# A change to a kernel

A Trainium2 kernel in raw Bass. Each change is traced through the code before it is run; then its result is given, and at the end why.

## The inputs

From the reference program:

~~~python
D_MODEL = 1024
BATCH = 1
SEQ = 512
DEPTH = 1
D_MIX = D_MODEL
SB_HEAD_DIM = 64
D_SB = D_MIX // 2
SB_HEADS = D_SB // SB_HEAD_DIM
BLOCK_Q = 128
D_LRU = D_MIX // 4
LRU_BLOCKS = 4
LRU_BLOCK = D_LRU // LRU_BLOCKS
LRU_CONV_WIDTH = 4
LRU_C = 8.0
D_CONF = D_MIX // 4
CONF_CONV_WIDTH = 31
D_IN = 3 * D_SB + 2 * D_LRU + 2 * D_CONF
N_GROUPS = 4
EXPERTS_PER_GROUP = 8
N_EXPERTS = N_GROUPS * EXPERTS_PER_GROUP
TOP_K_FINE = 2
D_EXPERT = D_MODEL // 2
MOE_BLOCK = 256
EPS = 1e-6
CTX_LEN = 256
GRID_W = 64
MIX_W = D_MODEL
F_W = MIX_W // 2
F_GROUPS = 4
F_GROUP_W = F_W // F_GROUPS
DN_W = MIX_W - F_W
DN_HEADS = 4
DK = DN_W // DN_HEADS
DV = DN_W // DN_HEADS
QK_W = DN_HEADS * DK
V_W = DN_HEADS * DV
CONV_CH = 2 * QK_W + V_W
W_IN = F_W + CONV_CH + V_W + 4 * DN_HEADS
CONV_K = 3
CHUNK = 64
N_EXPERTS_2 = N_GROUPS * EXPERTS_PER_GROUP
TOP_K = 2
D_EXPERT_2 = D_MODEL // 2
MOE_BLOCK_2 = 128
_drawn_inputs = setup_inputs
def setup_inputs(seed=0):
    out = dict(first_inputs(seed))
    for name, value in second_inputs(seed + 1).items():
        if name != "x":
            out[name + "_2"] = value
    return out
def setup_inputs(seed=0):
    import zlib
    import numpy as np
    out = dict(_drawn_inputs(seed))
    spreads = {}
    factors = {'lru_ba': 8.0,
     'lru_bx': 6.032,
     'conf_ln_b': 3.786,
     'conf_pw_b': 2.976,
     'ctx_2': 8.0,
     'c_ctx_2': 8.0,
     'b_mod_2': 6.599,
     'norm1_g_2': 8.0,
     'onorm_g_2': 8.0,
     'norm2_g_2': 8.0,
     'b_group_2': 8.0,
     'b_router_2': 8.0,
     'final_g_2': 2.84}
    for name, (base, spread) in spreads.items():
        noise = np.random.default_rng([zlib.crc32(name.encode()), seed]).standard_normal(out[name].shape)
        drawn = base * np.exp(spread * noise) if base else spread * noise
        out[name] = jnp.asarray(drawn.astype(out[name].dtype))
    for name, factor in factors.items():
        out[name] = (out[name] * factor).astype(out[name].dtype)
    return out
~~~

## The kernel

This version passes the check below. Parts that the changes do not touch are left out, as marked.

~~~python
from contextlib import ExitStack
import concourse.bass as bass
from concourse import mybir
ALU = mybir.AluOpType
ACT = mybir.ActivationFunctionType
F32 = mybir.dt.float32
I32 = mybir.dt.int32
U32 = mybir.dt.uint32
AX = mybir.AxisListType.X
P = 128
T = 512
D = 1024
KD = D // P
TT = T // P
# ... lines 15 to 22 left out
CAP = 64
NOV = 2 * T // CAP - 1
FIXED = 3
TWICE = 6
BLOCKS = [[(p, 0) for p in range(NE)], []]
# ... lines 28 to 33 left out
NB = [len(b) for b in BLOCKS]
BASE = [0, NB[0]]
LASTB = [{p: n for n, (p, _) in enumerate(b)} for b in BLOCKS]
FIRSTB = [{p: n for n, (p, _) in reversed(list(enumerate(b)))} for b in BLOCKS]
NBLK = [n + NOV for n in NB]
# ... lines 39 to 45 left out
LN_EXP = "natural_log_exp_and_others"
# ... lines 47 to 63 left out
class Banks:
    def __init__(self, banks, full, free):
        self.banks, self.full, self.free, self.names = banks, full, free, []
    def deal(self, pe, name):
        n = len(self.names)
        if n >= len(self.banks):
            pe.wait_ge(self.free, n - len(self.banks) + 1)
        self.names.append(name)
        return self.banks[n % len(self.banks)]
# ... lines 73 to 76 left out
def build(nc, a, out):
    with ExitStack() as ctx:
# ... lines 79 to 81 left out
        def S(name):
            if name not in sems:
                sems[name] = ctx.enter_context(nc.semaphore(name))
            return sems[name]
# ... lines 86 to 88 left out
        arena = sb("arena", [P, 6 * UNIT])
# ... lines 90 to 93 left out
        smallf = sb("smallf", [P, 740])
        smalli = sb("smalli", [P, 144 + NOV + 1 + NE], I32)
        psum = [ctx.enter_context(nc.psum_tensor(f"bank{i}", [P, 512], F32)) for i in range(8)]
        modd = dram("modd", (2, 6 * D))
# ... lines 98 to 105 left out
        def area(slot, at, n):
            o = slot * UNIT + at
            return arena[:, o:o + n]
        def chunks(ap, w):
            return ap.rearrange("p (c n) -> p c n", n=w)
        def bc(ap, axis, shape):
            return ap.unsqueeze(axis).to_broadcast(shape)
        taken = [0]
        def small(n):
            o = taken[0]
            taken[0] += n
            assert taken[0] <= 740
            return smallf[:, o:o + n]
        eps, one, gq8, lam8, lamt = small(1), small(1), small(1), small(2), small(4)
        ssq, rstd, cs = small(4), small(4), small(2 * KD)
        mAn, mBn, mAp, mBp = small(KD), small(KD), small(KD), small(KD)
        aX, aC = small(KD), small(KD)
# ... lines 123 to 129 stand in the diff
        homes_any = smalli[:, 54:108]
        stage = smalli[0:CAP, 108:110]
        stage_y = smalli[:, 110:112]
        idx8 = chunks(smalli[:, 112:144].bitcast(U32), 8)
        ovt = smalli[0:1, 144:144 + NOV + 1]
        ordt = smalli[0:1, 144 + NOV + 1:144 + NOV + 1 + NE]
        V = Banks(psum[0:4], S("full_v"), S("free_v"))
# ... lines 137 to 151 left out
        second = [cols(a["w_in_2"], n) for n in (2, 1, 3, 0, 4)]
# ... lines 153 to 160 left out
        def unit(u, rows=KD):
# ... lines 162 to 173 left out
        NBUF = 9
        SPOT = [0, 1, 2, 3, 4, 6, 7, 5, 8]
        ARENA = [0, 3, 2]
        def home(m, j, p):
            i = STREAM[m].index((j, p))
            rows = 4 if j == 2 else KD
# ... lines 180 to 182 left out
            if spot < RING:
                sem, count = landed(U_MOE[1] + spot)
                return unit(U_MOE[1] + spot, rows), (sem, count + 16 * turn)
            sem, earlier = ((S("ctx_in"), 1), (S("ctx_w"), 2), (S("held"), 0))[spot - RING]
            return area(ARENA[spot - RING], 0, UNIT).rearrange("p (c n) -> p c n", c=rows), (sem, 16 * (earlier + turn + 1))
# ... lines 188 to 225 left out
        x_tok = chunks(area(1, 0, 4096), D)
# ... lines 227 to 233 left out
        ys = [area(5, 1536 + 512 * i, 512) for i in range(2)]
        GU, XT, Y, HT = psum[0:4]
# ... lines 236 to 254 left out
        at_block = [chunks(area(4, 3072, 2 * TT * (n + 1)), n + 1) for n in NBLK]
        from_block = [chunks(area(4, 1536, 2 * TT * (n + 1)), n + 1) for n in NBLK]
        over = area(4, 256, NE * (T // CAP - 1)).rearrange("p (e j) -> p e j", e=NE)
        in_place = chunks(area(4, 2048, 2 * TT * CAP), CAP)
        place = route(2 * TT)
# ... lines 260 to 267 stand in the diff
        csq = chunks(area(3, 2048, 2048), CTX)
        kc = chunks(area(3, 2048, 1024), CTX)
        Kc = area(3, 3072, 1024).rearrange("p (t h n) -> p t h n", t=TC, h=4)
        Vc = area(0, 0, 1024).rearrange("p (t h n) -> p t h n", t=TC, h=4)
# ... lines 272 to 325 left out
        def positive(eng, sem, val):
            if not isinstance(val, int) or val > 0:
                eng.wait_ge(sem, val)
        def settle(eng, sem, val):
            if isinstance(val, int):
                if val > 0:
                    eng.wait_ge(sem, val)
            else:
                eng.wait_ge(sem, val)
                eng.sem_inc(S(f"passed_{eng.engine.name}"), 1)
        block = ctx.enter_context(nc.Block())
        @block.tensor
        def _(pe):
# ... lines 339 to 363 left out
            def context():
# ... lines 365 to 370 left out
                for k in range(KD):
                    r = 64 * (k % 2)
                    mm = pe.matmul(b[r:r + 16, 0:CTX], gw[:, k, :], hTc[:, k, :], start=(k < 2), stop=(k >= KD - 2),
                                   skip_group_check=True)
# ... lines 375 to 584 left out
            def scores(h):
# ... lines 586 to 589 left out
                for c in (0, 1, 3, 2):
                    pe.matmul(zpart(z, c), qk[r:r + HD, 4 + h // 2, P * c:P * c + P],
                              qk[r:r + HD, h // 2, P * c:T], start=(c != 3), stop=False,
                              skip_group_check=True)
                for c in range(4):
                    mm = pe.matmul(zpart(z, c)[:, 0:P], M["ident"], far, start=False, stop=True,
                                   skip_group_check=True)
                mm.then_inc(S("z_ready"), 1)
            def decays(h):
                z = zbanks[h % 2]
                pe.wait_ge(S("sp_raw"), 3 * (h + 1))
                for c in range(4):
                    for c2 in range(c, 4):
                        mm = pe.matmul(zpart(z, c)[:, P * (c2 - c):], M["nge"] if c2 == c else M["nones"],
                                       kpart(spb[h % 2], c2), start=False, stop=(c2 == 3),
                                       skip_group_check=True)
# ... lines 606 to 689 left out
            def experts(m):
                n0, last = BASE[m], NB[m] - 1
# ... lines 692 to 697 left out
                def gate_up(n):
# ... lines 699 to 704 left out
                    for c in range(KD):
                        x = xTs[u][:, CAP * c:CAP * c + CAP]
                        pe.matmul(GU[0:CAP, :], x, wg_[:, c, :], start=(c == 0), stop=(c == KD - 1),
                                  skip_group_check=True)
                        mm = pe.matmul(GU[CAP:2 * CAP, :], x, wu_[:, c, :], start=(c == 0), stop=(c == KD - 1),
                                       skip_group_check=True)
                    mm.then_inc(S("gu_done"), 1)
                def down(n):
# ... lines 713 to 718 left out
                    for c in range(4):
                        x = hTs[u][:, CAP * c:CAP * c + CAP]
                        pe.matmul(Y[0:CAP, :], x, wd_[:, c, 0:512], start=(c == 0), stop=(c == 3),
                                  skip_group_check=True)
                        mm = pe.matmul(Y[CAP:2 * CAP, :], x, wd_[:, c, 512:1024], start=(c == 0), stop=(c == 3),
                                       skip_group_check=True)
# ... lines 725 to 747 left out
                beyond_y = S(f"beyond_y{m}")
                for name in ("y_taken", "h_done", "xs_ready", "hts_ready"):
                    pe.wait_ge(S(name), n0 + last + 1)
                pe.sem_inc(beyond_y, 2)
                baton = S(f"beyond{m}")
                pe.wait_ge(S("routed"), m + 1)
                n_over = pe.value_load(ovt[0:1, NOV:NOV + 1], min_val=0, max_val=NOV)
                with nc.tensor.Fori(0, (NOV + 1) // 2) as i:
                    for q in range(2):
                        with pe.If(n_over > i * 2 + q):
# ... lines 758 to 764 left out
                            mm.then_inc(baton, 1)
                            settle(pe, S(f"beyond_w{m}{q}"), (i + 1) * 48)
                            settle(pe, baton, at + 3)
                            for c in range(KD):
                                x = xTs[0][:, CAP * c:CAP * c + CAP]
                                pe.matmul(GU[0:CAP, :], x, wg_[:, c, :], start=(c == 0), stop=(c == KD - 1),
                                          skip_group_check=True)
                                mm = pe.matmul(GU[CAP:2 * CAP, :], x, wu_[:, c, :], start=(c == 0),
                                               stop=(c == KD - 1), skip_group_check=True)
                            mm.then_inc(baton, 1)
# ... lines 775 to 778 left out
                            mm.then_inc(baton, 1)
                            settle(pe, baton, at + 8)
                            for c in range(4):
                                x = hTs[0][:, CAP * c:CAP * c + CAP]
                                pe.matmul(Y[0:CAP, :], x, wd_[:, c, 0:512], start=(c == 0), stop=(c == 3),
                                          skip_group_check=True)
                                mm = pe.matmul(Y[CAP:2 * CAP, :], x, wd_[:, c, 512:1024], start=(c == 0),
                                               stop=(c == 3), skip_group_check=True)
                            mm.then_inc(beyond_y, 1)
                            settle(pe, baton, at + 9)
            def moe(m):
# ... lines 790 to 815 left out
                for c in range(2 * TT):
                    mm = pe.matmul(b[0:CAP, 0:NBLK[m] + 1], in_place[:, c, :], from_block[m][:, c, :],
                                   start=(c == 0), stop=(c == 2 * TT - 1))
                mm.then_inc(V.full, 1)
                b = V.deal(pe, f"spots{m}")
                pe.wait_ge(S("placed"), 2 * m + 2)
                for c in range(2 * TT):
                    for r in (0, CAP):
# ... lines 824 to 829 stand in the diff
            pe.wait_ge(CS.free, len(CS.names))
            for t in range(TT):
                pe.wait_ge(S("xn2"), t + 1)
                for half in range(2):
                    b = C.deal(pe, f"turnX{t}{half}")
                    for j in range(4):
                        mm = pe.transpose(hd(b, j), xn2[:, t, P * (4 * half + j):P * (4 * half + j) + P], M["ident"])
# ... lines 837 to 839 left out
            for k in range(KD):
                r = 64 * (k % 2)
                mm = pe.matmul(b[r:r + 16, :], gw[:, k, :], hT0[:, k, :], start=(k < 2), stop=(k >= KD - 2),
                               skip_group_check=True)
# ... lines 844 to 948 left out
            def fourier(g):
# ... lines 950 to 954 left out
                for odd, (c0, s0, s1) in enumerate(BINS):
                    for s in (2 * odd, 2 * odd + 1):
                        pe.matmul(b[:, c0:s0], AB[:, s, g, 0:P], w[:, s, 0:s0 - c0], start=(s == 0), stop=(s % 2 == 1),
                                  skip_group_check=True)
# ... lines 959 to 1004 left out
            for n in range(2):
                w = use(U_OUT2 + n)
                banks = {t: None if n else V.deal(pe, f"outB0{t}") for t in TORDER}
                def part(t, ks):
                    if n:
                        banks[t] = V.deal(pe, f"outB1{t}")
                    for k in ks:
                        y = y2f[:, k, P * t:P * t + P] if k < 4 else y2o[:, k - 4, P * t:P * t + P]
                        mm = pe.matmul(banks[t][:, :], y, w[:, k, :], start=(k == 0), stop=(k == KD - 1),
                                       skip_group_check=True)
# ... lines 1015 to 1030 left out
        def _(sp):
# ... lines 1032 to 1040 left out
            def load_e(m, i, e=None):
# ... lines 1042 to 1045 left out
                    sp.wait_ge(*used_by[U_MOE[0] + i - RING])
                elif i >= NBUF:
                    sp.wait_ge(*spent(m, *STREAM[m][i - NBUF]))
                elif SPOT[i] < RING:
# ... lines 1050 to 1059 stand in the diff
                if plain[u] is None:
                    sp.sem_inc(landed(u)[0], 16)
                    return
                rows = plain[u].shape[1]
                sp.dma_start(unit(u, rows), plain[u]).then_inc(landed(u)[0], 16)
# ... lines 1065 to 1088 left out
            sp.dma_start(x_tok, a["x"].rearrange("(t p) d -> p t d", p=P)).then_inc(S("x_again"), 16)
            def experts(m):
# ... lines 1091 to 1109 left out
                    sp.wait_ge(S("ordered"), 1)
                expert = {}
                for i in range(NBUF if m else RING, len(STREAM[m])):
                    j, p = STREAM[m][i]
# ... lines 1114 to 1119 stand in the diff
                with nc.sync.Fori(0, (NOV + 1) // 2) as i:
                    for q in range(2):
                        with sp.If(n_over > i * 2 + q):
                            settle(sp, beyond_y, i * 2 + (q + 1))
                            e = sp.value_load(ovt[0:1, bass.ds(i * 2 + q, 1)], min_val=0, max_val=NE - 1)
                            for j, w in enumerate(expert_weights[m]):
                                src = w[bass.ds(e, 1)].rearrange("e p c n -> (e p) c n")
# ... lines 1127 to 1130 left out
            for q in range(2):
                sp.wait_ge(S(f"stored{q}"), 16 * (NB[0] // 2))
# ... lines 1133 to 1138 left out
            sp.dma_start(x2d.rearrange("(t p) d -> p t d", p=P), x_tok).then_inc(S("x2_out"), 16)
# ... lines 1140 to 1163 left out
            sp.dma_start(x_tok, x2d.rearrange("(t p) d -> p t d", p=P)).then_inc(S("x2_again"), 16)
            sp.dma_start(g2row, modd[0:1, 2 * D:3 * D].partition_broadcast(P)).then_inc(S("x2_again"), 16)
            sp.dma_start(b2row, a["bmod"][:, 2 * D:3 * D].partition_broadcast(P)).then_inc(S("x2_again"), 16)
# ... lines 1167 to 1170 left out
            load_e(1, 5)
            experts(1)
            sp.wait_ge(C.free, len(C.names))
            sp.wait_ge(S("y_taken"), BASE[1] + NB[1])
# ... lines 1175 to 1187 stand in the diff
        def _(pool):
            def experts(m):
                pool.wait_ge(V.free, V.at(f"slots{m}"))
                pool.wait_ge(S("xn_out"), 16 * TT * (m + 1))
                n0 = BASE[m]
                halves = yd[m].rearrange("r (h n) -> (r h) n", h=2)
                def gather(n):
                    u = n % 2
                    positive(pool, S("xt_done"), n0 + n - 1)
# ... lines 1197 to 1201 left out
                def scatter(n):
                    u = n % 2
                    pool.wait_ge(S("y_taken"), n0 + n + 1)
                    pool.indirect_dma_start(
                        out=halves, out_offset=bass.IndirectOffsetOnAxis(ap=homes_any[:, n:n + 1], axis=0),
                        in_=ys[u], in_offset=None, bounds_check=4 * T - 1, oob_is_err=False)\
                        .then_inc(S(f"stored{u}"), 16)
# ... lines 1209 to 1215 left out
                baton = S(f"beyond{m}")
                n_over = pool.value_load(ovt[0:1, NOV:NOV + 1], min_val=0, max_val=NOV)
                with nc.gpsimd.Fori(0, (NOV + 1) // 2) as i:
                    for q in range(2):
# ... lines 1220 to 1225 stand in the diff
                            settle(pool, S(f"beyond_s{m}"), i * 2 + (q + 1))
                            pool.indirect_dma_start(
                                out=xg[q], out_offset=None, in_=xnd[m],
                                in_offset=bass.IndirectOffsetOnAxis(ap=stage[:, q:q + 1], axis=0),
                                bounds_check=T - 1, oob_is_err=False)\
                                .then_inc(S(f"beyond_x{m}{q}"), 16)
                            settle(pool, baton, i * 16 + (8 * q + 25))
# ... lines 1233 to 1237 left out
                pool.sem_inc(S("yd_done"), 1)
# ... lines 1239 to 1266 left out
        def _(act):
            def chain(ins):
                chained[0] += 1
                ins.then_inc(S("act_chain"), 1)
                act.wait_ge(S("act_chain"), chained[0])
            chained = [0]
            A = act.activation
            def take(name, banks=C):
                act.wait_ge(banks.full, banks.at(name))
                return banks.bank(name)
            def take_root(name, dst, width, n=T, banks=C):
# ... lines 1278 to 1280 left out
                A(dst, dst, ACT.Exp, scale=-0.5).then_inc(banks.free, 1)
            def context():
                act.wait_ge(S("ctx_in"), 16)
                for k in range(KD):
                    A(csq[:, k, :], hTc[:, k, :], ACT.Square).then_inc(S("sq_ctx"), 1)
# ... lines 1286 to 1294 left out
                A(gtot[:, 0:TC], gtot[:, 0:TC], ACT.Ln, bias=one).then_inc(S("gate_ln"), 1)
# ... lines 1296 to 1298 left out
                for n in range(4, 12):
                    if n == 5:
                        act.wait_ge(S("cums_in"), 1)
                        for o, i in ((egl, gtot), (kbs, gcum), (kds, kds)):
                            A(o[:, 0:TC], i[:, 0:TC], ACT.Exp).then_inc(S("gate_exp"), 1)
# ... lines 1304 to 1404 left out
            def taken_v(s):
                A(vtok[:, s, :], take(f"v{s}")[:, :], ACT.Copy).then_inc(C.free, 1)
# ... lines 1407 to 1411 left out
            for c in range(2):
                A(sq2[:, c, :], dwo[:, c, :], ACT.Square).then_inc(S("sq_ln"), 1)
# ... lines 1414 to 1416 left out
            for c in range(2):
                A(lnx[:, c, :], lnx[:, c, :], ACT.Silu, bias=pcol("lnb", c), scale=pcol("lng", c)).then_inc(S("ln_silu"), 1)
            taken_v(3)
            act.preload_act_table_set(LN_EXP)
            for e in range(2):
                A(dwo[:, e, :], take(f"pw{e}")[:, :], ACT.Identity, bias=pcol("pwb", e)).then_inc(C.free, 1)
            act.wait_ge(C.free, C.at("pw1"))
            for c in range(2):
                A(sqC[:, c, :], dwo[:, c, :], ACT.Square).then_inc(S("sq_y"), 1)
            def softplus(h):
# ... lines 1427 to 1434 left out
                A(lnb, lnb, ACT.Ln, bias=one).then_inc(S("ln_ready"), 1)
            def squared(p):
                act.wait_ge(S("o_taken"), p + 1)
                A(sqA[:, p, :], yA[:, p, :], ACT.Square).then_inc(S("sq_y"), 1)
# ... lines 1439 to 1441 left out
            A(root_c, root_c, ACT.Exp, scale=-0.5).then_inc(S("root_c"), 1)
            softplus(1)
            for h in range(NH):
# ... lines 1445 to 1448 left out
                for b, w in ((0, 512), (1, 512), (2, 256)):
                    A(wb[h % 2][:, 512 * b:512 * b + w], z[b][:, 0:w], ACT.Exp).then_inc(S("w_raw"), 1)
# ... lines 1451 to 1457 left out
            def tokens(m, order):
                act.preload_act_table_set(LN_EXP)
                for t in order:
                    act.wait_ge(V.free, V.at(f"out{'AB'[m]}1{t}"))
                    chain(A(xn_tok[:, order[-1], :], x_tok[:, t, :], ACT.Square, accum_out=ssq[:, t:t + 1]))
                    for half in range(2):
                        A(hT3[:, 4 * half:4 * half + 4, P * t:P * t + P], chunks(take(f"turn{m}{t}{half}")[:, :], P),
                          ACT.Copy).then_inc(C.free, 1)
                    chain(A(rstd[:, t:t + 1], ssq[:, t:t + 1], ACT.Ln, bias=eps, scale=1.0 / D))
                    A(rstd[:, t:t + 1], rstd[:, t:t + 1], ACT.Exp, scale=-0.5).then_inc(S("rms_ready"), 1)
            def experts(m):
                act.wait_ge(S("coarse"), m + 1)
                A(ex, ex, ACT.Exp).then_inc(S("coarse_exp"), 1)
                act.wait_ge(S("fine"), m + 1)
                A(ev, dv, ACT.Exp).then_inc(S("fine_exp"), 1)
                n0 = BASE[m]
                def take_y(n):
                    q = n % 2
                    act.wait_ge(S("y_done"), n0 + n + 1)
                    positive(act, S(f"stored{q}"), 16 * ((n0 + n) // 2))
                    A(ys[q], Y[:, :], ACT.Copy).then_inc(S("y_taken"), 1)
                def step(n, beside):
                    q = n % 2
                    act.wait_ge(S("gu_done"), n0 + n + 1)
# ... lines 1482 to 1488 stand in the diff
                beside = iter(()) if m else context()
# ... lines 1490 to 1501 stand in the diff
                        act.wait_ge(baton, i * 8 + 20)
# ... lines 1503 to 1510 stand in the diff
            act.preload_act_table_set(LN_EXP)
            for t in range(TT + 1):
                if t < TT:
                    act.wait_ge(S("x2_ready"), t + 1)
                    chain(A(junk, x_tok[:, t, :], ACT.Square, accum_out=ssq[:, t:t + 1]))
                    chain(A(rstd[:, t:t + 1], ssq[:, t:t + 1], ACT.Ln, bias=eps, scale=1.0 / D))
                    A(rstd[:, t:t + 1], rstd[:, t:t + 1], ACT.Exp, scale=-0.5).then_inc(S("rms_ready"), 1)
                if t:
                    for half in range(2):
                        b = take(f"turnX{t - 1}{half}")
                        for j in range(4):
                            k = 4 * half + j
                            ins = A(hT0[:, k, P * (t - 1):P * t], hd(b, j), ACT.Identity, scale=aX[:, k:k + 1],
                                    bias=mc[:, MC.index("x0"), k:k + 1])
                        ins.then_inc(C.free, 1)
            def root2(n):
                b, o = take(f"ssx{n}"), rootn[QKV.index(n) % 2]
                chain(A(o, b[:, :], ACT.Ln, bias=eps))
                act.sem_inc(C.free, 1)
                A(o, o, ACT.Exp, scale=-0.5).then_inc(S("root2"), 1)
            def turned2(n):
                kt = Ktok if n < 8 else Vtok
                A(kt[:, :, n % 4, :], chunks(take(f"tx{n}")[:, :], P), ACT.Copy).then_inc(C.free, 1)
            def decays2(t):
                for d in range(2):
                    b = take(f"row{d}{t}")
                    for h in range(4):
                        ins = A(hd(E[d][t], h), hd(b, h), ACT.Abs, bias=gcum[:, TC + t, 4 * d + h:4 * d + h + 1],
                                scale=-1.0)
                    chain(ins)
                    act.sem_inc(C.free, 1)
                    A(E[d][t], E[d][t], ACT.Exp, scale=-1.0).then_inc(S("dec_exp"), 1)
# ... lines 1543 to 1547 left out
            A(gtot[:, TC:], gtot[:, TC:], ACT.Ln, bias=one).then_inc(S("gate_ln"), 1)
            for i in range(16):
# ... lines 1550 to 1554 left out
                if i == 3:
                    act.wait_ge(S("cums_in"), 2)
                    for o, x_ in ((egl, gtot), (kbs, gcum), (egc, gcum), (kds, kds)):
                        A(o[:, TC:], x_[:, TC:], ACT.Exp).then_inc(S("gate_exp"), 1)
# ... lines 1559 to 1564 left out
                if i < 12:
# ... lines 1566 to 1568 left out
                    if i < 8:
# ... lines 1570 to 1572 left out
                        A(sqn[i % 2], c_, ACT.Square).then_inc(S("sq2x"), 1)
# ... lines 1574 to 1578 left out
            for s in range(TT):
                A(AB[:, s, 2:4, :], take(f"ab{s}1")[:, :].rearrange("p (g n) -> p g n", g=2), ACT.Copy).then_inc(C.free, 1)
            def copy(name, dst):
                A(dst, take(name)[:, :], ACT.Copy).then_inc(C.free, 1)
# ... lines 1583 to 1593 left out
            def o_root(i):
# ... lines 1595 to 1601 left out
                A(r, r, ACT.Exp, scale=-0.5).then_inc(S("o_rms"), 1)
# ... lines 1603 to 1622 left out
            o_turned(1)
            o_root(2)
            o_root(3)
            o_turned(2)
# ... lines 1627 to 1638 stand in the diff
            def chain(ins):
                chained[0] += 1
                ins.then_inc(S("dve_chain"), 1)
                dve.wait_ge(S("dve_chain"), chained[0])
            def take(name, banks=V):
                dve.wait_ge(banks.full, banks.at(name))
                return banks.bank(name)
# ... lines 1646 to 1655 left out
            TTo, TS, STT, CP = dve.tensor_tensor, dve.tensor_scalar, dve.scalar_tensor_tensor, dve.tensor_copy
# ... lines 1657 to 1660 left out
            def context():
# ... lines 1662 to 1676 left out
                CP(gt[:, 0:TC], take("gates", CV)[:, 0:16 * TC].rearrange("p (t n) -> p t n", n=16)).then_inc(CV.free, 1)
                own("gates", CV)
                dve.sem_inc(S("gates_in"), 1)
                chain(TTo(gcum[:, 0:TC], gt[:, 0:TC, 8:16], bc(pcol("dtb", 0, 8), 1, [P, TC, 8]), ALU.add))
                STT(gtot[:, 0:TC], gcum[:, 0:TC], -1.0, gcum[:, 0:TC], ALU.mult, ALU.min).then_inc(S("gate_neg"), 1)
                for n in range(4, 12):
                    if n == 4:
                        dve.wait_ge(S("gate_ln"), 1)
                        chain(STT(gval[:, 0:TC], gcum[:, 0:TC], 0.0, gtot[:, 0:TC], ALU.max, ALU.add))
                        TTo(gval[:, 0:TC], gval[:, 0:TC], bc(nega, 1, [P, TC, 8]), ALU.mult).then_inc(S("gval"), 1)
                    if n == 5:
                        b = take("cums", CV)
                        CP(gcum[:, 0:TC], b[:, 0:8 * TC].rearrange("p (t n) -> p t n", n=8))
                        CP(gtot[:, 0:TC], b[:, 8 * TC:16 * TC].rearrange("p (t n) -> p t n", n=8)).then_inc(CV.free, 1)
                        own("cums", CV)
                        TTo(kds[:, 0:TC], gtot[:, 0:TC], gcum[:, 0:TC], ALU.subtract).then_inc(S("cums_in"), 1)
# ... lines 1693 to 1697 left out
                    CP(padc[:, 1:CTX + 1], take(f"pc{n}", CV)[:, 0:CTX]).then_inc(CV.free, 1)
# ... lines 1699 to 1703 left out
                    STT(coc, padc[:, 2:CTX + 2], pcol("cw2", 9 * n + 5), coc, ALU.mult, ALU.add).then_inc(S("conv2x"), 1)
# ... lines 1705 to 1894 left out
            def taken(p):
# ... lines 1896 to 1935 left out
            def experts(m, order):
# ... lines 1937 to 1959 left out
                TTo(dv, v8[:, :, 1], v8[:, :, 0], ALU.subtract).then_inc(S("fine"), 1)
# ... lines 1961 to 1983 left out
                CP(cnt, b[:, TT * NE:TT * NE + NE]).then_inc(V.free, 1)
                own(f"rank{m}")
                home = pcol("base0", 0, NE)
                if m:
# ... lines 1988 to 1993 left out
                    dve.sem_inc(V.free, 1)
# ... lines 1995 to 1997 left out
                    dve.sem_inc(S("ordered"), 1)
                    dve.sem_inc(V.free, 1)
# ... lines 2000 to 2024 left out
                nblk, at_, from_ = NBLK[m], at_block[m], from_block[m]
                at3 = [P, 2 * TT, nblk + 1]
                chain(TTo(at_, bc(s12, 2, at3), bc(pcol("slot0", 0, nblk + 1), 1, at3), ALU.is_ge))
                dve.tensor_reduce(place, at_, AX, ALU.add)
                chain(TTo(from_, at_, bc(pcol("tokg", 0, 2 * TT), 2, at3), ALU.mult))
# ... lines 2030 to 2035 stand in the diff
                chain(CP(step_[0:CAP], b[0:CAP, 0:nblk]))
                chain(TTo(step_[0:CAP], step_[0:CAP], b[0:CAP, 1:nblk + 1], ALU.subtract))
                TS(slots_any[:, 0:2], step_[0:CAP, 0:2], NOWHERE, T - 1.0, ALU.add, ALU.min)
                TS(slots_any[:, 2:nblk], step_[0:CAP, 2:nblk], NOWHERE, None, ALU.add).then_inc(V.free, 1)
                chain(TTo(ovc, bc(ove[0:1], 1, [1, NOV, NE]), bc(pcol("io15", 0, NOV)[0:1], 2, [1, NOV, NE]), ALU.is_le))
                chain(dve.tensor_reduce(ovf[0:1, 0:NOV], ovc, AX, ALU.add))
                CP(ovf[0:1, NOV:NOV + 1], ove[0:1, NE - 1:NE])
                chain(TS(ovf[0:1, 0:NOV], ovf[0:1, 0:NOV], float(NE - 1), None, ALU.min))
                CP(ovt, ovf[0:1, 0:NOV + 1]).then_inc(S("routed"), 1)
                dve.sem_inc(S(f"beyond{m}"), 17)
                b = take(f"spots{m}")
# ... lines 2047 to 2053 stand in the diff
                    positive(dve, S("gu_done"), n0 + n - 1)
                    o = chunks(xTs[q], CAP)
                    ins = TTo(o, chunks(XT[:, :], CAP), bc(gain, 2, [P, KD, CAP]), ALU.mult)
                    if shift is not None:
                        ins.then_inc(S("x_gained"), 1)
                        dve.wait_ge(S("x_gained"), n + 1)
                        ins = TTo(o, o, bc(shift, 2, [P, KD, CAP]), ALU.add)
                    ins.then_inc(S("xs_ready"), 1)
                def step(n):
                    q = n % 2
                    dve.wait_ge(S("silu_done"), n0 + n + 1)
                    positive(dve, S("ht_done"), n0 + n - 1)
# ... lines 2066 to 2068 left out
                beside = iter(()) if m else context()
                for n in range(NB[m]):
                    step(n)
                    next(beside, None)
# ... lines 2073 to 2082 stand in the diff
                        dve.wait_ge(baton, i * 8 + 18)
                        o = chunks(xTs[0], CAP)
                        ins = TTo(o, chunks(XT[:, :], CAP), bc(gain, 2, [P, KD, CAP]), ALU.mult)
                        if shift is not None:
                            ins.then_inc(S(f"beyond_g{m}"), 1)
                            dve.wait_ge(S(f"beyond_g{m}"), i + 1)
                            ins = TTo(o, o, bc(shift, 2, [P, KD, CAP]), ALU.add)
# ... lines 2090 to 2095 stand in the diff
                STT(o, mc[:, MC.index(name), :], 1.0, pcol(g, 0, KD), ALU.add, ALU.mult)
            CP(mBn, mc[:, MC.index("x3"), :])
            CP(mBp, mc[:, MC.index("x3p"), :]).then_inc(S("gains"), 1)
            dve.wait_ge(S("gains"), 2)
            dve.wait_ge(S("y_done"), NB[0])
            dve.memset(pad2[0], 0.0)
            dve.memset(pad2[1], 0.0)
            for t in range(TT + 1):
                if t < TT:
# ... lines 2105 to 2107 left out
                    STT(o, yg2[t][1], w12[:, TT + t:TT + t + 1], o, ALU.mult, ALU.add).then_inc(S("x2_ready"), 1)
                if t:
                    dve.wait_ge(S("rms_ready"), TT + t)
                    TS(xn2[:, t - 1, :], x_tok[:, t - 1, :], rstd[:, t - 1:t], None, ALU.mult).then_inc(S("xn2"), 1)
# ... lines 2112 to 2121 left out
            for i in range(12):
                n = QKV[i]
                if i == 1:
                    CP(gt[:, xs_], take("gates")[:, 0:16 * TT].rearrange("p (t n) -> p t n", n=16)).then_inc(V.free, 1)
                    own("gates")
                    dve.sem_inc(S("gates_in"), 1)
                    chain(TTo(gcum[:, xs_], gt[:, xs_, 8:16], bc(pcol("dtb", 0, 8), 1, [P, TT, 8]), ALU.add))
                    STT(gtot[:, xs_], gcum[:, xs_], -1.0, gcum[:, xs_], ALU.mult, ALU.min).then_inc(S("gate_neg"), 1)
                    dve.wait_ge(S("gate_ln"), 2)
                    chain(STT(gval[:, xs_], gcum[:, xs_], 0.0, gtot[:, xs_], ALU.max, ALU.add))
                    TTo(gval[:, xs_], gval[:, xs_], bc(nega, 1, [P, TT, 8]), ALU.mult).then_inc(S("gval"), 1)
                pad, o = pad2[i % 2], co[i % 4]
                o8 = o.rearrange("p (r c) -> p r c", c=64)
                CP(pad[:, 1:9, 1:65], take(f"px{n}")[:, :].rearrange("p (r c) -> p r c", c=64)).then_inc(V.free, 1)
# ... lines 2136 to 2145 left out
                if i == 2:
                    b = take("cums")
                    CP(gcum[:, xs_], b[:, 0:8 * TT].rearrange("p (t n) -> p t n", n=8))
                    CP(gtot[:, xs_], b[:, 8 * TT:16 * TT].rearrange("p (t n) -> p t n", n=8)).then_inc(V.free, 1)
                    own("cums")
                    TTo(kds[:, xs_], gtot[:, xs_], gcum[:, xs_], ALU.subtract).then_inc(S("cums_in"), 1)
# ... lines 2152 to 2157 left out
                if 7 <= i <= 10:
# ... lines 2159 to 2168 left out
                    dve.sem_inc(V.free, 1)
# ... lines 2170 to 2233 left out
            for n in range(N2):
                ahead = inverse(n + 1) if n + 1 < N2 else iter(())
                for d in range(2):
# ... lines 2237 to 2240 left out
                    dve.sem_inc(V.free, 1)
                    TTo(vx, vx, RX[d], ALU.subtract).then_inc(S("rhs_c"), 1)
# ... lines 2243 to 2265 left out
                if n >= 2:
                    dve.sem_inc(S("o_done"), 2)
# ... lines 2268 to 2283 left out
            for n in range(2):
                for i, t in enumerate(TORDER):
                    o = x_tok[:, t, 512 * n:512 * n + 512]
                    chain(TTo(mixt[i % 2], take(f"outB{n}{t}")[:, :], g2row[:, 512 * n:512 * n + 512], ALU.mult))
                    TTo(o, mixt[i % 2], o, ALU.add).then_inc(V.free, 1)
                    if n and i == TT - 2:
                        logit(1, TORDER, 0)
            for i in range(TT - 1):
# ... lines 2292 to 2314 stand in the diff
    p, f = np.arange(P)[:, None], np.arange(P)[None, :]
    same = p // 16 == f // 16
    m = {
        "ident": p == f, "ones": p == p + 0 * f, "lt": p < f, "le": p <= f, "ge": p >= f,
# ... lines 2319 to 2337 left out
def kernel(**inputs):
# ... lines 2339 to 2347 left out
    def rows(v):
# ... lines 2349 to 2378 left out
    parts.update(keyr=rows(ahead), keyc=down_rows(ahead), iop=down_rows(by_e),
                 rbase=down_rows([CAP * FIRSTB[1][p] for p in at_rank]),
                 rcap=down_rows([CAP * (2 if p in TWICE_AT else 1) for p in at_rank]))
# ... lines 2382 to 2415 left out
~~~

## The check

Each version is built for the chip and then run in the instruction-level simulator with its race detector on. The run must end, and the outputs must be finite and agree with the reference within bounds. A version can fail by a data race, a semaphore race, a deadlock, NaN or inf, wrong values, a read of memory that it has not written, or a refusal by the build. The simulator fills memory that was never written with NaN and refuses most reads of bytes that still belong to an earlier tile.

## Change 1, to the kernel above

~~~diff
--- before.py
+++ after.py
@@ -123,7 +123,10 @@
         mc = chunks(small(8 * KD), KD)
         MC = ["x0", "x1", "x3", "x4", "x3p", "x4p", "c0", "c1"]
         gt = chunks(small(6 * 16), 16)
+        gates_at = taken[0]
         beta, gval, gcum, gtot, kbs, kds, egl = (chunks(small(48), 8) for _ in range(7))
+        share = smallf[:, gates_at:gates_at + 54]
+        stage_w = smallf[:, gates_at + 54:gates_at + 55]
         nega = small(8)
         w12 = small(8)
         slots_any = smalli[0:CAP, 0:54]
@@ -260,8 +263,8 @@
         steps_ = route(max(NBLK))
         ovc = area(4, 3520, NOV * NE)[0:1].rearrange("p (i e) -> p i e", e=NE)
         yg = [[area(2 - 2 * (t // 2), 2048 * (t % 2) + 1024 * k, 1024) for k in range(2)] for t in range(TT)]
-        m5row, fgrow, b5row = area(3, 0, D), area(3, D, D), area(4, 0, D)
-        fin = [area(3, 2048 + D * i, D) for i in range(2)]
+        share_at = chunks(area(5, 0, 2 * TT * NBLK[1]), NBLK[1])
+        m5, b5, fgrow = area(5, 2560, 512), area(5, 3072, 512), area(3, D, D)
         hT0 = chunks(area(0, 0, 4096), T)
         wkc, wvc = (chunks(area(i, 0, 4096), 512) for i in (0, 2))
         hTc = chunks(area(3, 0, 2048), CTX)
@@ -824,6 +827,13 @@
                         mm = pe.matmul(b[r:r + CAP, 0:NBLK[m] + 1], in_place[:, c, :], at_block[m][:, c, :],
                                        start=(c == 0), stop=(c == 2 * TT - 1), skip_group_check=True)
                 mm.then_inc(V.full, 1)
+                if m:
+                    b = V.deal(pe, "shares")
+                    for c in range(2 * TT):
+                        for r in (0, CAP):
+                            mm = pe.matmul(b[r:r + CAP, 0:NBLK[1]], in_place[:, c, :], share_at[:, c, :],
+                                           start=(c == 0), stop=(c == 2 * TT - 1), skip_group_check=True)
+                    mm.then_inc(V.full, 1)
                 experts(m)
             moe(0)
             pe.wait_ge(CV.free, len(CV.names))
@@ -1050,10 +1060,12 @@
                     sp.wait_ge(*used_by[U_MOE[1] + SPOT[i] - RING])
                 src = w[p] if e is None else w[bass.ds(e, 1)].rearrange("e p c n -> (e p) c n")
                 sp.dma_start(dst, src).then_inc(sem, 16)
-            def load_y(m, tiles):
+            def load_y(m, tiles, second=None):
                 for t in range(TT):
                     for k in range(2):
                         sp.dma_start(tiles[t][k], yd[m][T * k + P * t:T * k + P * t + P, :]).then_inc(S(f"y_in{t}"), 16)
+                    if second and t == 0:
+                        second()
             def load(u):
                 if u >= RING:
                     sp.wait_ge(*used_by[u - RING])
@@ -1114,6 +1126,11 @@
                     if m and j == 0:
                         expert[p] = sp.value_load(ordt[0:1, RANK[p]:RANK[p] + 1], min_val=0, max_val=NE - 1)
                     load_e(m, i, expert.get(p))
+                    if m and i == NBUF:
+                        for r in range(2):
+                            half, at = slice(CAP * r, CAP * r + CAP), 5 * D + 512 * r
+                            sp.dma_start(m5[half], modd[0:1, at:at + 512].partition_broadcast(CAP)).then_inc(S("rows"), 16)
+                            sp.dma_start(b5[half], a["bmod"][:, at:at + 512].partition_broadcast(CAP)).then_inc(S("rows"), 16)
                 beyond_y = S(f"beyond_y{m}")
                 sp.wait_ge(S("routed"), m + 1)
                 n_over = sp.value_load(ovt[0:1, NOV:NOV + 1], min_val=0, max_val=NOV)
@@ -1175,13 +1192,10 @@
             for q in range(2):
                 sp.wait_ge(S(f"stored{q}"), 16 * ((BASE[1] + NB[1]) // 2))
             sp.wait_ge(S("yd_done"), 2)
-            load_y(1, yg)
-            sp.dma_start(m5row, modd[0:1, 5 * D:6 * D].partition_broadcast(P)).then_inc(S("rows"), 16)
-            sp.dma_start(b5row, a["bmod"][:, 5 * D:6 * D].partition_broadcast(P)).then_inc(S("rows"), 16)
-            sp.dma_start(fgrow, a["fg"].partition_broadcast(P)).then_inc(S("rows"), 16)
+            load_y(1, yg, lambda: sp.dma_start(fgrow, a["fg"].partition_broadcast(P)).then_inc(S("rows"), 16))
             for t in range(TT):
                 sp.wait_ge(S("out_ready"), t + 1)
-                sp.dma_start(out[P * t:P * t + P, :], fin[t % 2]).then_inc(S(f"out{t % 2}"), 16)
+                sp.dma_start(out[P * t:P * t + P, :], yg[t][1]).then_inc(S(f"out{t % 2}"), 16)
             sp.wait_ge(S("out0"), 16 * 2)
             sp.wait_ge(S("out1"), 16 * 2)
         @block.gpsimd
@@ -1220,6 +1234,8 @@
                         with pool.If(n_over > i * 2 + q):
                             pool.wait_ge(S("xt_done"), n0 + NB[m])
                             settle(pool, baton, i * 16 + (8 * q + 2))
+                            if m:
+                                pool.tensor_copy(stage_w, share[:, bass.ds(i * 2 + (NB[m] + q), 1)])
                             pool.tensor_copy(stage[:, q:q + 1], slots_any[:, bass.ds(i * 2 + (NB[m] + q), 1)])
                             pool.tensor_copy(stage_y[:, q:q + 1], homes_any[:, bass.ds(i * 2 + (NB[m] + q), 1)])\
                                 .then_inc(S(f"beyond_s{m}"), 1)
@@ -1482,7 +1498,7 @@
                     positive(act, S("h_done"), n0 + n - 1)
                     A(sg[q][CAP:2 * CAP, :], GU[0:CAP, :], ACT.Silu).then_inc(S("silu_done"), 1)
                     next(beside, None)
-                    if n:
+                    if n and m == 0:
                         take_y(n - 1)
                     act.wait_ge(S("ht_done"), n0 + n + 1)
                     A(hTs[q], HT[:, 0:4 * CAP], ACT.Copy).then_inc(S("hts_ready"), 1)
@@ -1490,12 +1506,14 @@
                 for n in range(NB[m]):
                     step(n, beside)
                     next(beside, None)
-                take_y(NB[m] - 1)
+                if m == 0:
+                    take_y(NB[m] - 1)
                 for _ in beside:
                     pass
                 baton = S(f"beyond{m}")
                 act.wait_ge(S("routed"), m + 1)
-                act.wait_ge(S("stored0"), 16 * ((n0 + NB[m]) // 2))
+                if m == 0:
+                    act.wait_ge(S("stored0"), 16 * ((n0 + NB[m]) // 2))
                 n_over = act.value_load(ovt[0:1, NOV:NOV + 1], min_val=0, max_val=NOV)
                 with nc.scalar.Fori(0, NOV) as i:
                     with act.If(n_over > i):
@@ -1503,8 +1521,9 @@
                         A(sg[0][CAP:2 * CAP, :], GU[0:CAP, :], ACT.Silu).then_inc(baton, 1)
                         act.wait_ge(baton, i * 8 + 23)
                         A(hTs[0], HT[:, 0:4 * CAP], ACT.Copy).then_inc(baton, 1)
-                        act.wait_ge(S(f"beyond_y{m}"), i + 3)
-                        A(ys[0], Y[:, :], ACT.Copy).then_inc(baton, 1)
+                        if m == 0:
+                            act.wait_ge(S("beyond_y0"), i + 3)
+                            A(ys[0], Y[:, :], ACT.Copy).then_inc(baton, 1)
                         settle(act, S(f"beyond_st{m}"), (i + 1) * 16)
             tokens(0, range(TT))
             experts(0)
@@ -1627,12 +1646,12 @@
             o_turned(3)
             tokens(1, TORDER)
             experts(1)
+            act.preload_act_table_set(LN_EXP)
             for t in range(TT):
                 act.wait_ge(S("x4_ready"), t + 1)
-                if t >= 2:
-                    act.wait_ge(S(f"out{t % 2}"), 16 * (t // 2))
-                chain(A(fin[t % 2], x_tok[:, t, :], ACT.Square, accum_out=ssq[:, t:t + 1]))
-                A(rstd[:, t:t + 1], ssq[:, t:t + 1], ACT.Sqrt, bias=eps, scale=1.0 / D).then_inc(S("rms4"), 1)
+                chain(A(yg[t][0], x_tok[:, t, :], ACT.Square, accum_out=ssq[:, t:t + 1]))
+                chain(A(rstd[:, t:t + 1], ssq[:, t:t + 1], ACT.Ln, bias=eps, scale=1.0 / D))
+                A(rstd[:, t:t + 1], rstd[:, t:t + 1], ACT.Exp, scale=-0.5).then_inc(S("rms4"), 1)
         @block.vector
         def _(dve):
             chained = [0]
@@ -2030,6 +2049,10 @@
                 chain(STT(place, place, -float(CAP), s12, ALU.mult, ALU.add))
                 TTo(in_place, bc(pcol("io64", 0, CAP), 1, [P, 2 * TT, CAP]), bc(place, 2, [P, 2 * TT, CAP]), ALU.is_equal)\
                     .then_inc(S("placed"), 1)
+                if m:
+                    each = [P, 2 * TT, nblk]
+                    chain(TTo(share_at, at_[:, :, 0:nblk], at_[:, :, 1:nblk + 1], ALU.subtract))
+                    TTo(share_at, share_at, bc(w12, 2, each), ALU.mult)
                 TTo(at_, at_, bc(pcol("toks", 0, 2 * TT), 2, at3), ALU.mult).then_inc(S("placed"), 1)
                 b = take(f"slots{m}")
                 step_ = steps_[:, 0:nblk]
@@ -2047,7 +2070,14 @@
                 chain(CP(step_, b[:, 0:nblk]))
                 chain(TTo(step_, step_, b[:, 1:nblk + 1], ALU.subtract))
                 TS(homes_any[:, 0:nblk], step_, 2.0, pcol("halfc"), ALU.mult, ALU.add).then_inc(V.free, 1)
+                if m:
+                    CP(share[:, 0:nblk], take("shares")[:, 0:nblk]).then_inc(V.free, 1)
                 n0 = BASE[m]
+                def take_y(n):
+                    q = n % 2
+                    dve.wait_ge(S("y_done"), n0 + n + 1)
+                    positive(dve, S(f"stored{q}"), 16 * ((n0 + n) // 2))
+                    STT(ys[q], Y[:, :], share[:, n:n + 1], m5, ALU.mult, ALU.mult).then_inc(S("y_taken"), 1)
                 def affine_x(n):
                     q = n % 2
                     dve.wait_ge(S("xt_done"), n0 + n + 1)
@@ -2073,10 +2103,19 @@
                     if n + 1 < NB[m]:
                         affine_x(n + 1)
                     next(beside, None)
+                    if m and n == 1:
+                        dve.wait_ge(S("rows"), 16 * 4)
+                        chain(TTo(m5, m5, b5, ALU.add))
+                    if m and n:
+                        take_y(n - 1)
+                if m:
+                    take_y(NB[m] - 1)
                 for _ in beside:
                     pass
                 baton = S(f"beyond{m}")
                 dve.wait_ge(S("routed"), m + 1)
+                if m:
+                    dve.wait_ge(S("stored0"), 16 * ((n0 + NB[m]) // 2))
                 n_over = dve.value_load(ovt[0:1, NOV:NOV + 1], min_val=0, max_val=NOV)
                 with nc.vector.Fori(0, NOV) as i:
                     with dve.If(n_over > i):
@@ -2090,6 +2129,10 @@
                         ins.then_inc(baton, 1)
                         dve.wait_ge(baton, i * 8 + 21)
                         TTo(hb[0], sg[0][CAP:2 * CAP, :], GU[CAP:2 * CAP, :], ALU.mult).then_inc(baton, 1)
+                        if m:
+                            dve.wait_ge(S("beyond_y1"), i + 3)
+                            STT(ys[0], Y[:, :], stage_w, m5, ALU.mult, ALU.mult).then_inc(baton, 1)
+                            settle(dve, S("beyond_st1"), (i + 1) * 16)
                         settle(dve, baton, i * 8 + 25)
             experts(0, range(TT))
             for g, name, o in (("h2n", "x4", mAn), ("h2p", "x4p", mAp)):
@@ -2292,23 +2335,20 @@
                 normed(1, TORDER, i)
             dve.sem_inc(S("gains"), 1)
             experts(1, TORDER)
-            dve.wait_ge(S("rows"), 48)
-            chain(TTo(m5row, m5row, b5row, ALU.add))
             for t in range(TT + 1):
                 if t < TT:
                     dve.wait_ge(S(f"y_in{t}"), 16 + 64)
-                    y0, y1 = yg[t]
                     o = x_tok[:, t, :]
-                    chain(TS(y0, y0, w12[:, t:t + 1], None, ALU.mult))
-                    chain(STT(y0, y1, w12[:, TT + t:TT + t + 1], y0, ALU.mult, ALU.add))
-                    chain(TTo(y0, y0, m5row, ALU.mult))
-                    chain(TTo(o, o, y0, ALU.add))
-                    dve.sem_inc(S("x4_ready"), 1)
+                    for y in yg[t]:
+                        ins = TTo(o, o, y, ALU.add)
+                        if y is yg[t][0]:
+                            chain(ins)
+                    ins.then_inc(S("x4_ready"), 1)
                 if t:
-                    s = t - 1
+                    if t == 1:
+                        dve.wait_ge(S("rows"), 16 * 5)
                     dve.wait_ge(S("rms4"), t)
-                    chain(dve.reciprocal(rstd[:, s:s + 1], rstd[:, s:s + 1]))
-                    STT(fin[s % 2], x_tok[:, s, :], rstd[:, s:s + 1], fgrow, ALU.mult, ALU.mult)\
+                    STT(yg[t - 1][1], x_tok[:, t - 1, :], rstd[:, t - 1:t], fgrow, ALU.mult, ALU.mult)\
                         .then_inc(S("out_ready"), 1)
 def square_matrices():
     import numpy as np
~~~

### Trace

1. The hunks, in order.
 - Views: `share` (54 columns) and `stage_w` (column 54) alias the `beta`/`gval` smalls. `share_at` is area 5 from 0, `m5` 2560:3072, `b5` 3072:3584. `m5row`, `b5row` and `fin` go; `fgrow` stays in area 3, 1024:2048.
 - PE, m=1: a `"shares"` deal from V, 16 matmuls.
 - SP: `load_y` gets a callback. Four row DMAs go out at `i == NBUF`. `fgrow` goes between y loads. Output leaves from `yg[t][1]`.
 - Pool, m=1: one copy into `stage_w`.
 - ACT, m=1: `take_y`, the `stored0` wait and the overflow Y copy go. The final root becomes Ln then Exp.
 - DVE: builds `share_at`, copies `share`, takes Y scaled, and does the overflow Y. The final combine is two adds.

2. Sizes. `NOV = 2*512/64 - 1 = 15`. The existing `slots_any = smalli[0:CAP, 0:54]` and `homes_any = smalli[:, 54:108]` bound `NBLK` at 54, so `share` holds it and column 54 is separate. `gates_at` is taken before 7 × 48 = 336 columns, so 55 stays inside. `share_at` is at most 8 × 54 = 432 columns, below `ys` at 1536; `ys` ends at 2560, where `m5` begins. `taken` does not grow.

3. Are the aliased smalls still live? `gval` and `beta` serve context() inside experts(0) and the second mixer. `share` is written only under `if m`, in experts(1, TORDER), after the DVE consumed outB. The printed gate readers all come before that.

4. Is the share value right? `at_` is `s12 >= slot0`, so column n minus column n+1 is one exactly for the block holding the entry. The first TTo is chained before the multiply by `bc(w12, 2, each)`, [P, 8, nblk]. Column order matches: the old combine used `w12[:, t]` for yd rows T*0 and `w12[:, TT + t]` for rows T*1, and `tokg` also has 2*TT columns. The in-place `at_` multiply by `toks` comes after, so the difference sees raw flags. The write of `w12` is in left-out lines; its inputs (`fine_exp`) precede routing, but its exact line cannot be seen.

5. Does PE read `share_at` too early? The multiply has no increment, but the next DVE instruction does: `.then_inc(S("placed"), 1)`. The Trainium skill's SBUF-independent PSUM page calls VectorE's queue strict FIFO, and the increment belongs to the later instruction on that pipe. PE waits `placed` at `2 * m + 2` = 4 before `spots1`, and `shares` follows. Closed.

6. Bank accounting. `shares` is dealt after `spots1`, full is incremented once, and DVE takes slots, spots, shares in the same order with one free each. `V.deal` waits for the bank's earlier tenant. Rows r=0 and r=64 lie in different quadrants, so each `start=(c == 0)` clears only its own, per the skill's PSUM page on zero regions. V's banks are also GU, XT, Y, HT; the entry waits of PE experts are left out. DVE's own first use of XT comes after `take("shares")`.

7. Does `m5` arrive before use? For m=1 the load loop starts at `NBUF` = 9, so the four DMAs follow `load_e(1, 9)`, which waits `spent(1, *STREAM[1][0])`. The code sets `expert[p]` at j == 0 and uses it for later j, so entry 0 should be a gate weight, released by gate_up. If its expert has two blocks, that release needs gate_up(1), whose inputs come from `affine_x(1)` at the end of DVE trip 0 and step(0). The DVE wait at n == 1 stands after step(1), which itself needed silu of block 1. So 16 × 4 = 64 arrives. The only later increment, `fgrow`, follows SP's `y_taken` wait, so 64 is met by these four alone. `chain` closes the add before take_y(0).

8. Layout of `m5`. Y rows 0:64 hold columns 0:512 and rows 64:128 hold 512:1024. The DMA places `5*D + 512*r` on rows 64r. The product per half is right. `STT(ys[q], Y, share[:, n], m5, mult, mult)` has one PSUM tensor, one SBUF tensor and a fp32 [P,1] scalar: legal.

9. Can moving take_y to DVE deadlock? Trip n is step(n), affine_x(n+1), take_y(n-1).
 - First: trip 0 takes nothing. Trip 1 does step(1), affine_x(2), then waits `y_done` 33 (n0 = 32). That needs down(0), hence h_done(0) and ACT's hTs(0), both earlier.
 - Middle, n=10: y_done(9) needs h_done(9) and hts(9). PE's blocks up to gate_up(10) and xT(11) have their DVE inputs already.
 - Last: take_y(NB-1) follows, before PE's wait for `n0 + last + 1`.
 - ACT no longer waits for Y, which only frees it.
 The remaining hazard is affine_x(n+1) needing gather(n+1): if Pool issues scatter(n-1) before gather(n+1), Pool would wait for y_taken(n-1) while DVE waits for the gather. Gather itself waits only `xt_done` of n-1 trips, two buffers ahead. The loop at 1209-1215 and PE's at 725-747 are left out, so this stays a residual risk rather than a finding.

10. `ys` reuse. take_y(n) waits `stored{q}` at 16*((32+n)//2): n=2 gives 272 = 17 scatters on q=0, sixteen from m=0 plus block 0. Right. Before the overflow loop DVE takes over ACT's removed `stored0` wait.

11. Overflow, m=1. Baton starts at 17. Per block: PE 18, DVE 19, PE 20, ACT 21, DVE 22, PE 23, ACT 24, DVE 25 now in place of ACT. Block 0: DVE waits beyond_y1 >= 3 (2 plus one down), writes `ys[0]`, increments to 25; Pool's `8*q + 25` passes, scatters, and both ACT and DVE settle on beyond_st1 at 16. Block 1 starts at 26. Last taken block has the same eight. No cycle.

12. `stage_w`. Pool writes it from `share[:, NB+k]`, after `xt_done` n0+NB, which follows DVE's later affine work. The following stage_y copy over all 128 partitions carries `beyond_s`; each Q7 core finishes its earlier instruction before the later, and the skill's GPSIMD page requires all eight cores for completion. The gather, PE and beyond_y then order the DVE read. Rewrite for block k follows Pool's settle on 25+8(k-1), after DVE's read. Closed.

13. Finish. Each t does x += y0 (chained), x += y1, x4_ready. ACT squares into `yg[t][0]` only after x4_ready, so DVE's read is over. Ln, chain, Exp at -0.5 gives the reciprocal root with the removed reciprocal no longer needed. DVE at t=1 waits rows 80, then writes `yg[t-1][1]` after rms4; the output DMA reads after out_ready. No tile is reused, so the removed `out` waits are unnecessary. `y_in` 16+64: two load_y calls give 64, and the other 16 is not printed; the count of y loads is unchanged. Areas 0, 2 and `fgrow` are loaded after `yd_done` 2.

14. Area 5 tenants. Does anything else occupy 0:432 or 2560:3584? Definitions of `xTs`, `hTs`, `sg`, `hb`, `xg` are left out. DVE-written tiles there would follow take("shares"); an early gather target at 0:432 would race, since an early gather waits for `slots1` but not for `shares`. No printed line places one there.

15. Weighing. No certain fault appears. The riskiest access is DVE's `STT(ys[q], Y[:, :], share..., m5)`: `y_done`, `stored{q}`, and `rows` 64 followed by `chain` cover Y, ys and m5. Unseen area 5 tenants and Pool's loop order remain. The forecast is a pass.

Verdict before the run: it passes the check (chance of passing: 71 in 100).

### Result

The version passed the check. It also gave the right result on a Trainium2 chip.

## Why change 1 passed

A near version failed with a data race:

~~~text
RaceCondition: Single-core race (core 0)
WRITE(arena) without proper synchronization with prior op READ(arena) that updates out0 to 16, but this WRITE only waited on out0 >= 0. The prior op is SDMA packets on HWDGE queue of SP (qSPDynamicHW) engines 0,1,2,3,4,5,6,7,8,9,10,11,12,13,14,15 (#311 on engine 0).
Prior Instruction I-7663 :  SP DMACopy wait:S[out_ready]>=1 out=[dt.float32@out_set:[[1024, 128], [1, 1024]]] in=[dt.float32@arena_set+14336:[[24576, 128], [1, 1024]]] queue=qSPDynamicHW mode=Copy oob_is_err=True cce_op=AluOpType.bypass single_packet=False ant_dge_precooked=True  update:S[out0]+=16
[cut]
~~~

From that version to this one:

~~~diff
--- before.py
+++ after.py
@@ -266,5 +266,4 @@
         share_at = chunks(area(5, 0, 2 * TT * NBLK[1]), NBLK[1])
         m5, b5, fgrow = area(5, 2560, 512), area(5, 3072, 512), area(3, D, D)
-        fin = [area(3, 2048 + D * i, D) for i in range(2)]
         hT0 = chunks(area(0, 0, 4096), T)
         wkc, wvc = (chunks(area(i, 0, 4096), 512) for i in (0, 2))
@@ -1197,5 +1196,5 @@
             for t in range(TT):
                 sp.wait_ge(S("out_ready"), t + 1)
-                sp.dma_start(out[P * t:P * t + P, :], fin[t % 2]).then_inc(S(f"out{t % 2}"), 16)
+                sp.dma_start(out[P * t:P * t + P, :], yg[t][1]).then_inc(S(f"out{t % 2}"), 16)
             sp.wait_ge(S("out0"), 16 * 2)
             sp.wait_ge(S("out1"), 16 * 2)
@@ -2350,5 +2349,5 @@
                         dve.wait_ge(S("rows"), 16 * 5)
                     dve.wait_ge(S("rms4"), t)
-                    STT(fin[(t - 1) % 2], x_tok[:, t - 1, :], rstd[:, t - 1:t], fgrow, ALU.mult, ALU.mult)\
+                    STT(yg[t - 1][1], x_tok[:, t - 1, :], rstd[:, t - 1:t], fgrow, ALU.mult, ALU.mult)\
                         .then_inc(S("out_ready"), 1)
 def square_matrices():
~~~

The easiest place to break was the output staging. The old ACT loop waited on `S(f"out{t % 2}")` before squaring into `fin[t % 2]`, and DVE's later write to the same tile followed through `rms4`. The change deletes that wait, so nothing orders an output DMA's read with a second write to the tile.

The near version kept two tiles: `fin[(t - 1) % 2]`. Its message names SP's DMACopy waiting `out_ready>=1` and reading `arena_set+14336`. That is 3 × 4096 + 2048, so `fin[0]`. The unordered write is not printed as an instruction; it is likely DVE's STT at t = 3, the second writer of `fin[0]`, with `out0 >= 0` only.

This version writes `yg[t - 1][1]` instead. By `area(2 - 2 * (t // 2), 2048 * (t % 2) + 1024 * k, 1024)` with k = 1, the four tiles are area 2 at 1024 and 3072, then area 0 at 1024 and 3072: disjoint, each written once for output. The tile's own y is read by the add that raises `x4_ready`; ACT then raises `rms4`, and DVE waits `rms4` before overwriting. SP reads after `out_ready`.

The rule comes from the message: a compute write to bytes that a DMA reads must be ordered after that DMA has completed, for example by a wait on its semaphore.

The trace in hindsight. Step 13 decided it: it saw that the removed `out` waits need no replacement because no output tile is written again, which is exactly what the near version lacks; it did not work out the four addresses. The open doubts of step 9 (Pool's loop order against DVE's `take_y`), step 14 (other tenants of area 5) and step 4 (where `w12` is written) rested on left-out lines. The pass settles them for the checked run only as far as no deadlock, race or wrong value appeared, and the chip run gave the right result.

To carry over. When a change removes a wait on an output DMA's semaphore, count the staging tiles: either each iteration has its own disjoint tile, or the next compute writer of a shared tile must still be ordered after that DMA.
